# Two-layer transformer trunk with latent, sparse and dilated attention plus routed experts

A Trainium2 kernel in Tile, and a series of changes to it. Each change is traced through the code, then its result is given.

For each of two layers the kernel projects the input with float32r weights split into high and low parts, runs an indexed sparse attention, a three-group dilated attention and a latent attention, and then routes tokens to 32 experts. Weight chunks stream through `slots` tag `U` and the `raw` tile, the PE accumulates into four PSUM tags of two banks each, the vector and scalar engines evacuate them, and gpsimd helps to normalise and rotate. Tiles of pool `at` share the tags `u`, `G` and `V`, while `ring` hands out 512-column pieces of `uc[0]` and `uc[1]`: four of kind `P` and five of kind `PT`. Deferred transposes wait in the Python list `pend`, which is emptied after the second `project` of each chunk from 3 to 8. The tile framework records each read and write and inserts the semaphores, and a tile receives its slot at its first write.

## The inputs

The reference program's inputs, by name, type and shape:

~~~text
x: float32 [1, 512, 1024]
positions: int32 [1, 512]
w_in: float32 [2, 1024, 3400]
mla_q_norm: float32 [2, 256]
mla_kv_norm: float32 [2, 128]
mla_w_uq: float32 [2, 256, 768]
mla_w_ukv: float32 [2, 128, 1024]
w_o: float32 [2, 1024, 1024]
ln1_g: float32 [2, 1024]
ln1_b: float32 [2, 1024]
router_group_w: float32 [2, 1024, 4]
router_group_b: float32 [2, 4]
router_expert_w: float32 [2, 4, 1024, 8]
router_expert_b: float32 [2, 4, 8]
expert_w_gate: float32 [2, 4, 8, 1024, 256]
expert_w_up: float32 [2, 4, 8, 1024, 256]
expert_w_down: float32 [2, 4, 8, 256, 1024]
ln2_g: float32 [2, 1024]
ln2_b: float32 [2, 1024]
~~~

## The kernel

This version passes the check below. Parts that the changes do not touch are left out, as marked.

~~~python
import numpy as np
from contextlib import ExitStack
import concourse.bass as bass
import concourse.tile as tile
from concourse import mybir
F32 = mybir.dt.float32
F32R = mybir.dt.float32r
BF = mybir.dt.bfloat16
I32 = mybir.dt.int32
AF = mybir.ActivationFunctionType
OP = mybir.AluOpType
AX = mybir.AxisListType
D, S, DEPTH = 1024, 512, 2
NT = S // 128
NK = D // 128
ALPHA = (2.0 * DEPTH) ** 0.25
LN_EPS, RMS_EPS = 1e-5, 1e-6
NEG = -1e30
TAKEN = -3e38
MLA_H, IDX_H, TOP_K = 8, 8, 128
MLA_SCALE, HEAD_SCALE, IDX_SCALE = 96.0 ** -0.5, 0.125, 32.0 ** -0.5 * 8.0 ** -0.5
NE, FH, CAP = 32, 256, 64
MAX_ITEMS = 16
UNIT = 3072
C1, C2, C3 = 6.25, 0.03125, 2016.0 * 2.0 ** -20
C4 = float(2 * np.pi - C1 - C2 - C3)
ROUND = 12582912.0
_W = dict(prev=128, mod4=128, tri=128, ident=128, causal=128, slot=128, freq=28, far=7, cand=8, exp=32, item=16, row=4)
# ... lines 29 to 32 left out
NCONST, KEPT = _n, 384
# ... lines 34 to 37 left out
    def put(name, v):
        c[:, CO[name][0]:CO[name][1]] = v
# ... lines 40 to 53 left out
def trunk(tc, a, out, dbg=None):
    nc = tc.nc
    V, A, G, PE, SP = nc.vector, nc.scalar, nc.gpsimd, nc.tensor, nc.sync
    dbg = dbg or {}
    es = ExitStack()
    with es:
        cp = es.enter_context(tc.tile_pool(name="cp", bufs=1))
        small = es.enter_context(tc.tile_pool(name="small", bufs=2))
        slots = es.enter_context(tc.tile_pool(name="slots", bufs=4))
        raws = es.enter_context(tc.tile_pool(name="raws", bufs=1))
        ums = es.enter_context(tc.tile_pool(name="ums", bufs=3))
        xhp = es.enter_context(tc.tile_pool(name="xhp", bufs=1))
        ps = es.enter_context(tc.tile_pool(name="ps", bufs=2, space=bass.MemoryType.PSUM))
        dr = es.enter_context(tc.tile_pool(name="dr", bufs=2, space=bass.MemoryType.DRAM))
        def bank(tag):
            return ps.tile([128, 512], F32, name=tag, tag=tag)
        turn = {}
        def copy(o, i, key="c", pattern="AV", scale=None):
            n = turn.get(key, 0)
            turn[key] = n + 1
# ... lines 74 to 80 left out
        def mm(o, l, r, start, stop):
            PE.matmul(o, l, r, start=start, stop=stop, skip_group_check=True)
        def warm(n):
            t = bank("o")
            for _ in range(n):
                mm(t, identb, bfc[:, 0:4].rearrange("p a b -> p (a b)"), True, True)
        cst = cp.tile([128, NCONST - KEPT], F32, name="cst")
        def cc(name):
            return cst[:, CO[name][0] - KEPT:CO[name][1] - KEPT]
        ident = cc("ident")
        bfc = cp.tile([128, 6, 128], BF, name="bfc")
        identb, prevb, causalb, mod4b, trib, onesb = (bfc[:, j] for j in range(6))
        posi = cp.tile([128, 2, NT], I32, name="posi")
        cosT = cp.tile([128, 2, NT, 28], F32, name="cosT")
        sinT = cp.tile([128, 2, NT, 28], F32, name="sinT")
        mhalf = cp.tile([128, 1], F32, name="mhalf")
        onesf = cp.tile([128, 128], F32, name="onesf")
        def setup():
            masks = carve(ring("P"), 0, [3, 128])
            SP.dma_start(cst, a["consts"][:, KEPT:])
            SP.dma_start(masks, a["consts"][:, 0:KEPT].rearrange("p (a b) -> p a b", a=3))
            SP.dma_start(posi, a["pos"])
            V.tensor_copy(bfc[:, 0], ident)
            V.tensor_copy(bfc[:, 2], cc("causal"))
            for j, m in enumerate((1, 3, 4)):
                V.tensor_copy(bfc[:, m], masks[:, j])
            V.memset(bfc[:, 5], 1.0)
            V.memset(mhalf, -0.5)
            V.memset(onesf, 1.0)
            posf = small.tile([128, 2, NT], F32, name="posf", tag="rr", bufs=8)
            V.tensor_copy(posf, posi)
            ang = small.tile([128, 8, 28], F32, name="ang", tag="pm", bufs=1)
            V.tensor_tensor(ang, posf.rearrange("p a b -> p (a b)").unsqueeze(2).to_broadcast([128, 8, 28]),
                            cc("freq").unsqueeze(1).to_broadcast([128, 8, 28]), OP.mult)
            n = small.tile([128, 8, 28], F32, name="n", tag="sel4", bufs=1)
            V.tensor_scalar(n, ang, float(1.0 / (2 * np.pi)), ROUND, op0=OP.mult, op1=OP.add)
            V.tensor_scalar(n, n, ROUND, None, op0=OP.subtract)
            for c in (C1, C2, C3, C4):
                V.scalar_tensor_tensor(ang, n, -c, ang, op0=OP.mult, op1=OP.add)
            pi = 3.1415925
            V.tensor_scalar(ang, ang, pi, -pi, op0=OP.min, op1=OP.max)
            A.activation(sinT.rearrange("p a b f -> p (a b) f"), ang, AF.Sin)
            V.scalar_tensor_tensor(n, ang, -1.0, ang, op0=OP.mult, op1=OP.max)
            V.tensor_scalar(n, n, -1.0, float(np.pi / 2), op0=OP.mult, op1=OP.add)
            A.activation(cosT.rearrange("p a b f -> p (a b) f"), n, AF.Sin)
        FR = {"m": (0, 16), "h": (16, 24), "i": (24, 28)}
        def rope(pool, x, order, kind, eng):
            H = x.shape[2]
            f0, f1 = FR[kind]
            h = f1 - f0
            x1, x2 = x[:, :, :, 0:h], x[:, :, :, h:2 * h]
            sh = [128, NT, H, h]
            c = cosT[:, order, :, f0:f1].unsqueeze(2).to_broadcast(sh)
            s = sinT[:, order, :, f0:f1].unsqueeze(2).to_broadcast(sh)
            t = pool.tile([128, 2, NT, H, h], F32, name="rt", tag="rt")
            eng.tensor_tensor(t[:, 0], x1, s, OP.mult)
            eng.tensor_tensor(t[:, 1], x2, s, OP.mult)
            eng.tensor_tensor(x1, x1, c, OP.mult)
            eng.tensor_tensor(x2, x2, c, OP.mult)
            eng.tensor_tensor(x1, x1, t[:, 1], OP.subtract)
            eng.tensor_tensor(x2, x2, t[:, 0], OP.add)
        wsp = {"n": 0, "r": 0}
        RAW = {}
        def raw_room():
            RAW[0] = raws.tile([128, UNIT], F32, name="raw", tag="raw")
        def carve(t, c, shape, dt=F32):
            n = int(np.prod(shape))
            v = t[:, c:c + n] if dt != BF else t[:, c:c + n // 2]
            v = v if dt == F32 else v.bitcast(dt)
            return v if len(shape) == 1 else v.rearrange("p (a b) -> p a b", a=shape[0])
        def pair_unit(pool, tag, bufs, nk, n):
            t = pool.tile([128, 2, nk, n], F32R, name=tag, tag=tag, bufs=bufs)
            return [(t, k) for k in range(nk)]
        def pair_units(n):
            return pair_unit(slots, "U", 4, 4, n) + pair_unit(slots, "U", 4, 4, n)
        def load_quarter(w, src, q, n, lo_on="VG"):
            t, k = w[2 * q]
            r = carve(RAW[0], 768 * (wsp["r"] % 4), [2, n])
            wsp["r"] += 1
            SP.dma_start(r, src[:, 2 * q:2 * q + 2, :])
            hi, lo = t[:, 0, k:k + 2, :], t[:, 1, k:k + 2, :]
            A.activation(hi, r, AF.Copy)
            e = G if lo_on[wsp["n"] % len(lo_on)] == "G" else V
            wsp["n"] += 1
            e.tensor_tensor(lo, r, hi.bitcast(F32), OP.subtract)
        def load_pair(src, n, lo_on="VG", w=None):
            w = w or pair_units(n)
            for q in range(4):
                load_quarter(w, src, q, n, lo_on)
            return w
        def split(hi, lo, x, e_hi="A", e_lo="V"):
            if e_hi == "A":
                A.activation(hi, x, AF.Copy)
            else:
                V.tensor_copy(hi, x)
            (V if e_lo == "V" else G).tensor_tensor(lo, x, hi.bitcast(F32), OP.subtract)
        def mm3(acc, xh, xl, w, c0, c1):
            for k in range(NK):
                t, j = w[k]
                wh, wl = t[:, 0, j, c0:c1], t[:, 1, j, c0:c1]
                mm(acc, xh(k), wh, k == 0, False)
                mm(acc, xh(k), wl, False, False)
                mm(acc, xl(k), wh, False, k == NK - 1)
        XH = {}
        chunks = [("w_in0", 328)] + [("w_in1", 384)] * 8
        def w_in_src(l, c):
            return a["w_in0"][l] if c == 0 else a["w_in1"][l, c - 1]
        pw = {}
        def norm_scale(st, eps):
            mv = small.tile([128, 5], F32, name="mv", tag="mv", bufs=4)
            V.bn_aggr(mv[:, 0:2], st.rearrange("p a b -> p (a b)"))
            V.tensor_scalar(mv[:, 1:2], mv[:, 1:2], eps, None, op0=OP.add)
            pw[0] = G.tensor_tensor(mv[:, 2:3], mv[:, 1:2], mhalf, OP.pow)
            V.tensor_scalar(mv[:, 3:4], mv[:, 2:3], -1.0, None, op0=OP.mult)
            return mv
        def norm_rows(z, eps):
            st = small.tile([128, 2, 6], F32, name="bst", tag="bst", bufs=4)
            for h in range(2):
                V.bn_stats(st[:, h], z[:, 512 * h:512 * h + 512])
            return norm_scale(st, eps)
        Wc = {}
        res_dram = None
        for l in range(DEPTH):
            attn = tc.tile_pool(name=f"attn{l}", bufs=1, reuse_waits="tile")
            at = attn.__enter__()
            vC = at.tile([128, 3, NT, 256], F32, name="vC", tag="V")
            ua, uc = ums.tile([128, UNIT], F32, name="ua", tag="Um"), [ums.tile([128, UNIT], F32, name=f"uc{j}", tag="Um") for j in range(2)]
            nring = {"P": 0, "PT": 0}
            def ring(kind, shape=(512,)):
                j = nring[kind] % (4 if kind == "P" else 5) + (0 if kind == "P" else 4)
                nring[kind] += 1
                return carve(uc[j // 6], 512 * (j % 6), list(shape))
            if l == 0:
                raw_room()
                xh = xhp.tile([128, 2, NK, S], F32R, name="xh", tag="xh")
                Wc[0, 0] = pair_units(328)
                for h in range(4):
                    load_quarter(Wc[0, 0], w_in_src(0, 0), h, 328, "G")
                    xr = at.tile([128, 2, S], F32, name="u", tag="u" if h < 3 else "G", bufs=3)
                    SP.dma_start(xr, a["xT"][:, 2 * h:2 * h + 2, :])
                    split(xh[:, 0, 2 * h:2 * h + 2], xh[:, 1, 2 * h:2 * h + 2], xr, "V", "V")
                XH[0] = xh
                Wc[0, 1] = load_pair(w_in_src(0, 1), 384)
            xh = XH[l]
            def stationary(i, perm):
                c = slice(i, None, 4) if perm else slice(128 * i, 128 * i + 128)
                return (lambda k: xh[:, 0, k, c]), (lambda k: xh[:, 1, k, c])
            def evac(acc, i, dests, key="p"):
                for (c0, c1, f) in dests:
                    copy(f(i), acc[:, c0:c1], key)
            def project(c, i, dests, perm=0):
                n = chunks[c][1]
                acc = bank("acc")
                xhi, xlo = stationary(i, perm)
                mm3(acc[:, :n], xhi, xlo, Wc[l, c], 0, n)
                evac(acc, i, dests)
            def load(c):
                if c < 9:
                    Wc[l, c] = load_pair(w_in_src(l, c), chunks[c][1])
            def transposes(dst, blocks, rows, scale=None, pattern="AV"):
                t = bank("T")
                for j, b in enumerate(blocks):
                    PE.transpose(t[:rows, 128 * j:128 * j + 128], b, ident)
                copy(dst, t[:rows, :128 * len(blocks)], "t", pattern, scale)
            def tokens(x, c0, c1):
                return [x[:, i, c0:c1] for i in range(NT)]
            load(2)
            if l == 0:
                setup()
            u = at.tile([128, NT, 328], F32, name="u", tag="u", bufs=3)
            u1 = at.tile([128, NT, 384], F32, name="u", tag="u", bufs=3)
            vB = carve(ua, 2048, [NT, 64])
            d0 = [(0, 328, lambda i: u[:, i, :])]
            d1_ = [(0, 320, lambda i: u1[:, i, 0:320]), (320, 384, lambda i: vB[:, i, :])]
            if l == 0:
                accs = [bank("acc"), bank("acc"), bank("o"), bank("o")]
                for k in range(NK):
                    t, j = Wc[l, 0][k]
                    wh, wl = t[:, 0, j], t[:, 1, j]
                    for i in range(NT):
                        xhi, xlo = stationary(i, 0)
                        mm(accs[i][:, :328], xhi(k), wh, k == 0, False)
                        mm(accs[i][:, :328], xhi(k), wl, False, False)
                        mm(accs[i][:, :328], xlo(k), wh, False, k == NK - 1)
                for i in range(NT):
                    evac(accs[i], i, d0)
# ... lines 267 to 272 left out
            ui = u[:, :, 0:288].rearrange("p t (h d) -> p t h d", h=9)
            rope(at, ui, 0, "i", V)
            rope(at, u[:, :, 288:320].unsqueeze(2), 0, "m", G)
            wi = at.tile([128, NT, IDX_H], F32, name="wi")
            V.tensor_scalar(wi, u[:, :, 320:328], IDX_SCALE, None, op0=OP.mult)
            rope(at, u1[:, :, 0:320].rearrange("p t (h d) -> p t h d", h=5), 0, "h", G)
            G.tensor_copy(u1[:, :, 320:384], u1[:, :, 256:320])
            load(3)
            lv = cp.tile([128, 2, NK, 2], F32, name="lv", tag="lv", bufs=2)
            SP.dma_start(lv, a["ln_cols"][l])
            nrm = cp.tile([128, 3], F32, name="nrm", tag="nrm", bufs=2)
            SP.dma_start(nrm, a["norms"][l])
            rw = cp.tile([128, NK, 36], F32, name="rw", tag="rw")
            SP.dma_start(rw, a["rw"][l])
            rb = cp.tile([128, 36], F32, name="rb", tag="rb")
            SP.dma_start(rb, a["rb"][l:l + 1, :].to_broadcast([128, 36]))
            y2 = dr.tile([S, D], F32, name="y2", tag="y2")
            zero = ring("P")
            G.memset(zero, 0.0)
            for r in range(NT):
                for h in range(2):
                    SP.dma_start(y2.rearrange("(p r) d -> p r d", r=NT)[:, r, 512 * h:512 * h + 512], zero)
            u2 = at.tile([128, NT, 384], F32, name="u", tag="u", bufs=3)
            d2_ = [(0, 384, lambda i: u2[:, i, :])]
            for i in range(2):
                project(2, i, d2_)
            kpe = carve(ua, 1536, [S])
            kTs = at.tile([128, S], F32R, name="kTs")
            qTa = at.tile([128, 2, 8, 128], F32R, name="qTa", tag="G", bufs=3)
            qTb = at.tile([128, 8, 128], F32R, name="qTb", tag="G", bufs=3)
            qTs = {1: qTa[:, 0], 2: qTa[:, 1], 3: qTb}
            acc_t, sel = {}, {}
            def idx_transposes(i):
                st = at.tile([128, 9, 4, 32], F32R, name="st", tag="G", bufs=3)
                q, k = ui[:, i, 0:8].unsqueeze(2).to_broadcast([128, 8, 2, 32]), ui[:, i, 8:9].to_broadcast([128, 2, 32])
                V.tensor_copy(st[:, 8, 0:2], k)
                V.tensor_tensor(st[:, 8, 2:4], k, st[:, 8, 0:2].bitcast(F32), OP.subtract)
                if i:
                    V.tensor_copy(st[:, 0:8, 0::2], q)
                    V.tensor_tensor(st[:, 0:8, 1::2], q, st[:, 0:8, 0::2].bitcast(F32), OP.subtract)
                t = bank("T")
                PE.transpose(t[:, 0:128], st[:, 8].rearrange("p a b -> p (a b)").bitcast(F32), ident)
                copy(kTs[:, 128 * i:128 * i + 128], t[:, 0:128], "t")
                if i:
                    for g in range(2):
                        t = bank("T")
                        for j in range(4):
                            PE.transpose(t[:, 128 * j:128 * j + 128],
                                         st[:, 4 * g + j].rearrange("p a b -> p (a b)").bitcast(F32), ident)
                        copy(qTs[i][:, 4 * g:4 * g + 4].rearrange("p a b -> p (a b)"), t, "t")
            def idx_scores(i):
                n = 128 * (i + 1)
                sc = ring("PT")
                acc_t[i] = sc
                G.memset(sc[:, 0:128 * i], 0.0)
                G.tensor_copy(sc[:, 128 * i:n], cc("causal"))
                for h in range(IDX_H):
                    s = bank("S" if h % 2 else "o")
                    mm(s[:, :n], qTs[i][:, h], kTs[:, :n], True, True)
                    r = ring("P")
                    A.activation(r[:, :n], s[:, :n], AF.Relu)
                    V.scalar_tensor_tensor(sc[:, :n], r[:, :n], wi[:, i, h:h + 1], sc[:, :n], op0=OP.mult, op1=OP.add)
            def choose():
                for r in range(TOP_K // 8):
                    for i in range(1, NT):
                        n = 128 * (i + 1)
                        m8 = small.tile([128, 8], F32, name="m8", tag="m8", bufs=4)
# ... lines 340 to 347 left out
            def step(n):
                for _ in range(n):
                    next(chooser, None)
# ... lines 351 to 354 left out
            idx_transposes(3)
            t = bank("T")
            for i in range(NT):
                PE.transpose(t[:96, 128 * i:128 * i + 128], u[:, i, 224:320], ident)
# ... lines 359 to 362 left out
            load(4)
            qB = carve(ua, 0, [2, S])
            kB = carve(ua, 1024, [S])
            for p in range(2):
                transposes(qB[:, p], tokens(u1, 128 * p, 128 * p + 128), 128, HEAD_SCALE)
            transposes(kB, tokens(u1, 256, 384), 128)
            cT = carve(uc[1], 1536, [3, S])
            def latent():
                ss = small.tile([128, NT, 2], F32, name="ss", tag="ss")
                for i in range(NT):
                    for j, (c0, c1) in enumerate(((0, 256), (256, 384))):
                        sq = ring("P", (256,))
                        A.activation(sq[:, :c1 - c0], u2[:, i, c0:c1], AF.Square, accum_out=ss[:, i, j:j + 1])
                V.tensor_scalar(ss[:, :, 0], ss[:, :, 0], 1.0 / 256, RMS_EPS, op0=OP.mult, op1=OP.add)
                V.tensor_scalar(ss[:, :, 1], ss[:, :, 1], 1.0 / 128, RMS_EPS, op0=OP.mult, op1=OP.add)
                G.tensor_tensor(ss, ss, mhalf.unsqueeze(1).to_broadcast([128, NT, 2]), OP.pow)
                for i in range(NT):
                    A.activation(u2[:, i, 0:256], u2[:, i, 0:256], AF.Copy, scale=ss[:, i, 0:1])
                    A.activation(u2[:, i, 256:384], u2[:, i, 256:384], AF.Copy, scale=ss[:, i, 1:2])
            def latent_transposes():
                for j in range(3):
                    transposes(cT[:, j], tokens(u2, 128 * j, 128 * j + 128), 128, nrm[:, j:j + 1])
            latent()
            qkC = []
            pend = []
            for g in range(3):
                perm = 1 if g else 0
                qk = at.tile([128, 4, S], F32, name="qk", tag="G", bufs=3)
                qkC.append(qk)
                for half in range(2):
                    c = 3 + 2 * g + half
                    load(c + 2)
                    if half == 0:
                        w = at.tile([128, NT, 384], F32, name="u", tag="u", bufs=3)
                        dests = [(0, 384, lambda i, w=w: w[:, i, :])]
                    else:
                        w = ring("PT", (NT, 128))
                        dests = [(0, 128, lambda i, w=w: w[:, i, :]), (128, 384, lambda i, g=g: vC[:, g, i, :])]
                    for i in range(NT):
                        project(c, i, dests, perm)
                        if i == 1:
                            while pend:
                                pend.pop(0)()
                        step(1)
                    H = 6 if half == 0 else 2
                    rope(at, w.rearrange("p t (h d) -> p t h d", h=H), perm, "h", G)
                    for p in range(3 if half == 0 else 1):
                        def post(qk=qk, w=w, p=p, j=p if half == 0 else 3):
                            transposes(qk[:, j], tokens(w, 128 * p, 128 * p + 128), 128, HEAD_SCALE if j < 2 else None)
                        pend.append(post)
                    if half == 0 and g == 0:
                        pend.append(latent_transposes)
            step(99)
            Wo = [load_pair(a["w_o0"][l, 0], 384)]
            EW = {}
            units = {"n": 0, "m": None}
            def unit(kind, name):
                pool, tag, bufs = dict(U=(slots, "U", 4), A=(ums, "Um", 3), R=(raws, "raw", 1), m=(units["m"], "m", 2))[kind]
                return pool.tile([128, UNIT], F32, name=name, tag=tag, bufs=bufs)
            def load_units(src):
                ws = []
                for u in range(2):
                    n = units["n"]
                    units["n"] += 1
                    ws.append(unit("UUAAARUUmm"[n % 10] if n < 2 * NE else "m", "w"))
                    SP.dma_start(ws[u], src(u))
                return ws
            def load_expert(e):
                EW[e] = load_units(lambda u: a["w_e"][l, e, u])
            load_expert(0)
            dp = xhp.tile([128, 2 * NK * S], F32, name="dp", tag="xh")
            stC = small.tile([128, 3, NT, 2, 4], F32, name="stC", tag="stC", bufs=1)
            def pblk(g, i, h):
                if g == 0:
                    if i == 0:
                        return dp[:, 128 * h:128 * h + 128]
                    o = 512 + 1024 * (i - 1) + 256 * h
                    return dp[:, o:o + 256]
                o = 3584 + 2048 * (g - 1) + 512 * i + 128 * h
                return dp[:, o:o + 128]
            def headT(t, p, h):
                return t[64 * (h % 2):64 * (h % 2) + 64, p + h // 2]
            def dil_unit(i, parts, m, keys):
                k0, n = keys
                s = bank(("S", "acc", "o")[turn.get("dil", 0) % 3])
                turn["dil"] = turn.get("dil", 0) + 1
                w = n * len(parts)
                mm(s[:, :w], identb, m, True, False)
                for j, (g, h) in enumerate(parts):
                    mm(s[:, n * j:n * j + n], headT(qkC[g], 0, h)[:, 128 * i:128 * i + 128],
                       headT(qkC[g], 2, h)[:, k0:k0 + n], False, True)
                gs, h0 = sorted({g for g, _ in parts}), parts[0][1]
                V.tensor_reduce(out=stC[:, gs[0]:gs[-1] + 1, i, 0, h0::2],
                                in_=s[:, :w].rearrange("p (g h k) -> p g h k", g=len(gs), h=2), op=OP.max, axis=AX.X, negate=True)
                for j, (g, h) in enumerate(parts):
                    A.activation(pblk(g, i, h), s[:, n * j:n * j + n], AF.Exp, bias=stC[:, g, i, 0, h:h + 1],
                                 accum_out=stC[:, g, i, 1, h:h + 1])
            m0 = causalb.unsqueeze(1).to_broadcast([128, 2, 128])
            m1 = bfc[:, 1:3].unsqueeze(1).to_broadcast([128, 2, 2, 128])
            m12 = bfc[:, 2:4].unsqueeze(2).to_broadcast([128, 2, 2, 128])
# ... lines 463 to 465 left out
                        dil_unit(i, [(0, f), (0, f + 2)], m1, (128 * (i - 1), 256))
                    else:
                        dil_unit(0, [(0, f), (0, f + 2)], m0, (0, 128))
            while pend:
                pend.pop(0)()
            for i in range(NT):
                for f in range(2):
                    dil_unit(i, [(1, f), (1, f + 2), (2, f), (2, f + 2)], m12, (128 * i, 128))
            d1 = dr.tile([S, 2, 8], F32, name="d1", tag="d1")
            for g in (1, 2):
                SP.dma_start(d1[:, g - 1].rearrange("(p r) c -> p r c", r=NT), stC[:, g].rearrange("p r a h -> p r (a h)"))
            stN = small.tile([128, NT, 2, 8], F32, name="stN", tag="stN", bufs=1)
            SP.dma_start(stN, d1.rearrange("(t p) g c -> p t g c", p=128))
            wt = small.tile([128, 5, NT, 4], F32, name="wt", tag="wt", bufs=1)
            wp = small.tile([128, NT, 2, 4], F32, name="wp", tag="wp", bufs=1)
            def dil_weights():
                negs = [stC[:, 0, :, 0, :], stN[:, :, 0, 0:4], stN[:, :, 1, 0:4]]
                sums = [stC[:, 0, :, 1, :], stN[:, :, 0, 4:8], stN[:, :, 1, 4:8]]
                V.tensor_tensor(wt[:, 3], negs[0], negs[1], OP.min)
                V.tensor_tensor(wt[:, 3], wt[:, 3], negs[2], OP.min)
                for g in range(3):
                    V.tensor_tensor(wt[:, g], wt[:, 3], negs[g], OP.subtract)
                A.activation(wt[:, 0:3], wt[:, 0:3], AF.Exp)
                V.tensor_tensor(wt[:, 3], wt[:, 0], sums[0], OP.mult)
# ... lines 490 to 493 left out
                wb = small.tile([128, NT, 2, 4], F32, name="wb", tag="wb", bufs=1)
# ... lines 495 to 497 left out
                d2 = dr.tile([S, 2, 4], F32, name="d2", tag="d2")
                SP.dma_start(d2.rearrange("(t p) g c -> p t g c", p=128), wb)
                SP.dma_start(wp, d2.rearrange("(p r) g c -> p r g c", r=NT))
            stages = []
            def turn_no():
                turn["sc"] = turn.get("sc", 0) + 1
                return turn["sc"]
            def run_stages():
                n = len(stages)
                for t in range(n + 2):
                    for s in (0, 2, 1):
                        if 0 <= t - s < n:
                            stages[t - s][s]()
                stages.clear()
            def nothing():
                pass
            def attention(heads, qT, kT, v, i_mask, units, finish):
                os_ = {}
                for i in range(NT):
                    n = 128 * (i + 1)
                    PT = {}
                    us = units(i)
                    for hs in us:
                        def scores(i=i, n=n, hs=hs, PT=PT):
                            nh = len(hs)
                            s = bank("S" if turn_no() % 2 else "acc")
                            for j, h in enumerate(hs):
                                mm(s[:, n * j:n * j + n], qT(h)[:, 128 * i:128 * i + 128], kT(h)[:, :n], True, False)
                                i_mask(i, s[:, n * j:n * j + n])
                            sv = s[:, :n * nh].rearrange("p (h k) -> p h k", h=nh)
                            st = small.tile([128, 3, 2], F32, name="st4", tag="st4", bufs=6)
                            V.tensor_reduce(out=st[:, 0, :nh], in_=sv, op=OP.max, axis=AX.X, negate=True)
                            pt = ring("P")
                            for j, h in enumerate(hs):
                                A.activation(pt[:, n * j:n * j + n], s[:, n * j:n * j + n], AF.Exp, bias=st[:, 0, j:j + 1],
                                             accum_out=st[:, 1, j:j + 1])
                            V.reciprocal(st[:, 2, :nh], st[:, 1, :nh])
                            for j, h in enumerate(hs):
                                V.tensor_scalar(pt[:, n * j:n * j + n], pt[:, n * j:n * j + n], st[:, 2, j:j + 1], None,
                                                op0=OP.mult)
                            PT[hs] = pt
                        def turn_(i=i, n=n, hs=hs, PT=PT):
                            pt = PT[hs]
                            for j, h in enumerate(hs):
                                PT[h] = ring("PT")
                                transposes(PT[h][:, :n], [pt[:, n * j + 128 * b:n * j + 128 * b + 128] for b in range(i + 1)],
                                           128, None, "AAV")
                        def values(i=i, PT=PT):
                            if not os_:
                                for p in range(heads // 2):
                                    os_[p] = bank("o")
                            for j in range(i + 1):
                                for h in range(heads):
                                    r = 64 * (h % 2)
                                    mm(os_[h // 2][r:r + 64, 128 * i:128 * i + 128], v(h, j), PT[h][:, 128 * j:128 * j + 128],
                                       j == 0, j == i)
                            if i == NT - 1:
                                for p in range(heads // 2):
                                    finish(os_[p], p)
                        stages.append((scores, turn_, values if hs == us[-1] else nothing))
            def dsa_mask(i, s):
                mm(s, identb, sel[i] if i else causalb, False, True)
            def mla_mask(i, s):
                mm(s[:, 128 * i:128 * i + 128], identb, causalb, False, True)
            oB = at.tile([128, 2, S], F32, name="oB", tag="u", bufs=3)
            attention(4, lambda h: qB[64 * (h % 2):64 * (h % 2) + 64, h // 2], lambda h: kB[64 * (h % 2):64 * (h % 2) + 64, :],
                      lambda h, j: vB[:, j, :], dsa_mask,
                      lambda i: [(0, 2), (1, 3)] if i < 2 else [(h,) for h in range(4)],
                      lambda o, p: A.activation(oB[:, p], o, AF.Copy))
            stages.insert(5, (dil_weights, nothing, nothing))
            oC = at.tile([128, 2, S], F32, name="oC", tag="u", bufs=3)
            for p in range(2):
                ob = {}
                for i in range(NT):
                    PT = {}
                    nb = 2 if i else 1
                    def scaled(p=p, i=i):
                        for h in (2 * p, 2 * p + 1):
                            V.tensor_scalar(pblk(0, i, h), pblk(0, i, h), wt[:, 0, i, h:h + 1], None, op0=OP.mult)
                            for g in (1, 2):
                                V.tensor_scalar(pblk(g, i, h), pblk(g, i, h), wp[:, i, g - 1, h:h + 1], None, op0=OP.mult)
                    def turn_(p=p, i=i, PT=PT, nb=nb):
                        for h in (2 * p, 2 * p + 1):
                            PT[h] = ring("PT")
                            blocks = [pblk(0, i, h)[:, 128 * b:128 * b + 128] for b in range(nb)]
                            blocks += [pblk(1, i, h), pblk(2, i, h)]
                            transposes(PT[h][:, :128 * len(blocks)], blocks, 128, None, "AAV")
# ... lines 585 to 602 left out
            OH = {}
            def finish(o, pair):
                split(OH[0][:, 0, pair], OH[0][:, 1, pair], o)
            def outputs():
                OH[0] = xhp.tile([128, 2, NK, S], F32R, name="oh", tag="xh")
                for p in range(2):
                    split(OH[0][:, 0, 4 + p], OH[0][:, 1, 4 + p], oB[:, p])
                    split(OH[0][:, 0, 6 + p], OH[0][:, 1, 6 + p], oC[:, p])
            vA = at.tile([128, NT, 512], F32, name="vA", tag="V")
            QK = {}
            def latent_v():
                wuv = ring("PT")
                SP.dma_start(wuv, a["w_uv"][l])
                for i in range(NT):
                    t = bank("acc")
                    mm(t, cT[:, 2, 128 * i:128 * i + 128], wuv, True, True)
                    copy(vA[:, i], t, "va")
            def latent_qk(p):
                wq = at.tile([128, 2, 192], F32, name="wq", tag="wq", bufs=2)
                SP.dma_start(wq, a["w_uq"][l, p])
                wk = at.tile([128, 128], F32, name="wk", tag="wk", bufs=2)
                SP.dma_start(wk, a["w_uk"][l, p])
                uq = at.tile([128, NT, 2, 96], F32, name="uq", tag="u", bufs=3)
# ... lines 626 to 631 left out
                qk = QK[p] = at.tile([128, 4, S], F32, name="qk", tag="G", bufs=3)
# ... lines 633 to 638 left out
            def latent_qT(p, uq):
                for h in range(2):
                    transposes(QK[p][:96, h], tokens(uq[:, :, h], 0, 96), 96, MLA_SCALE)
            UQ = {}
            def prepare(p):
                return ((lambda: UQ.update({p: latent_qk(p)})), nothing, (lambda: latent_qT(p, UQ[p])))
# ... lines 645 to 655 left out
            Lg = small.tile([128, NT, 36], F32, name="Lg", tag="Lg", bufs=1)
            rwg = cp.tile([128, NK, 36], F32, name="rwg", tag="rwg")
# ... lines 658 to 664 left out
            rsum = small.tile([128, 36], F32, name="rsum", tag="rsum", bufs=1)
            V.tensor_copy(rsum, t[:, 64:100])
            yn, zT, bst = {}, {}, {}
            def out_proj(i, c, c0, c1):
                acc = bank("acc")
                mm3(acc[:, :c1 - c0], lambda k: oh[:, 0, k, 128 * i:128 * i + 128],
                    lambda k: oh[:, 1, k, 128 * i:128 * i + 128], Wo[c], 0, c1 - c0)
                V.scalar_tensor_tensor(yn[i][:, c0:c1], yn[i][:, c0:c1], ALPHA, acc[:, :c1 - c0],
                                       op0=OP.mult, op1=OP.add)
            def zt(i, k0, k1):
                z = yn[i]
                transposes(zT[i][:, k0:k1].rearrange("p a b -> p (a b)"), [z[:, 128 * k:128 * k + 128] for k in range(k0, k1)], 128)
            w1 = pair_unit(at, "V", 1, 4, 384) + pair_unit(at, "u", 3, 2, 384) + pair_unit(at, "u", 3, 2, 384)
            for i in range(NT):
                if i % 2 == 0:
                    yg = at.tile([128, 2, D], F32, name="yn", tag="G", bufs=3)
# ... lines 681 to 687 left out
            for i in range(NT):
                out_proj(i, 1, 384, 768)
                bst[i] = small.tile([128, 2, 6], F32, name="bst", tag="bst", bufs=4)
                V.bn_stats(bst[i][:, 0], yn[i][:, 0:512])
                if i == 0:
                    zg = at.tile([128, 2, NK, 128], F32, name="zg", tag="G", bufs=3)
                zT[i] = zg[:, i] if i < 2 else at.tile([128, NK, 128], F32, name="zT", tag="u", bufs=3)
# ... lines 695 to 697 left out
            for i in range(NT):
# ... lines 699 to 709 left out
                lt = small.tile([128, 36], F32, name="lt", tag="lt")
                V.scalar_tensor_tensor(lt, rsum, mv[:, 0:1], t[:, :36], op0=OP.mult, op1=OP.subtract)
                V.scalar_tensor_tensor(Lg[:, i], lt, mv[:, 3:4], rb, op0=OP.mult, op1=OP.add)
                V.tensor_tensor(mv[:, 4:5], mv[:, 0:1], mv[:, 3:4], OP.mult)
                e1 = A.activation(z, z, AF.Identity, scale=mv[:, 2:3], bias=mv[:, 4:5])
            yh = xhp.tile([128, 2, NT, D], F32R, name="yh", tag="xh")
            with tc.issue_after(e1.ins), tc.issue_after(pw[0].ins):
# ... lines 717 to 719 left out
            moe = tc.tile_pool(name=f"moe{l}", bufs=1, reuse_waits="tile")
            mo = moe.__enter__()
            def sm(shape, name, dt=F32):
                return small.tile([128] + shape, dt, name=name, tag=name, bufs=1)
# ... lines 724 to 734 left out
            pe_ = sm([NT, 4], "pe_")
            V.tensor_tensor(pe_, Lg[:, :, 0:4], gm.unsqueeze(2).to_broadcast([128, NT, 4]), OP.subtract)
            A.activation(pe_, pe_, AF.Exp)
            ptop = sm([NT], "ptop")
# ... lines 739 to 748 left out
            sel_ = small.tile([128, NT, 8, 4], F32, name="sel_", tag="pm", bufs=1)
            hot = sm([NT, 8], "hot")
            gb = ghot.unsqueeze(2).to_broadcast([128, NT, 8, 4])
            V.tensor_tensor(hot, hot1, hot2, OP.add)
            V.tensor_tensor(sel_, gb, hot.unsqueeze(3).to_broadcast([128, NT, 8, 4]), OP.mult)
            warm(24)
            selb = small.tile([128, NT, NE], BF, name="selb", tag="selb", bufs=1)
            sf = sel_.rearrange("p t e g -> p t (e g)")
            V.tensor_copy(selb, sf)
            pos = bank("S")
            for i in range(NT):
                for j in range(i):
                    mm(pos[:, NE * i:NE * i + NE], onesb, selb[:, j], j == 0, False)
                mm(pos[:, NE * i:NE * i + NE], trib, selb[:, i], i == 0, True)
            for j in range(NT):
                mm(pos[:, 128:128 + NE], onesb, selb[:, j], j == 0, j == NT - 1)
            warm(10)
            posm = sm([NT, NE], "posm")
            V.scalar_tensor_tensor(posm, pos[:, 0:128].rearrange("p (t e) -> p t e", t=NT), 1.0, sf, op0=OP.add, op1=OP.mult)
            V.tensor_scalar(posm, posm, -1.0, None, op0=OP.add)
            V.tensor_tensor(m2, m2, m1, OP.subtract)
            A.activation(m2, m2, AF.Exp)
            V.scalar_tensor_tensor(ptop, m2, 1.0, ptop, op0=OP.add, op1=OP.mult)
# ... lines 772 to 776 left out
            wt_ = small.tile([128, NT, 8, 4], F32, name="wt_", tag="sel4", bufs=1)
# ... lines 778 to 781 left out
            V.tensor_copy(tok[:, :, 1], wt_)
            V.tensor_tensor(tok[:, :, 2], wt_, tok[:, :, 1].bitcast(F32), OP.subtract)
            last_on = {}
            units["m"] = mo
            def gate_up(w, k):
                return w[0][:, 512 * k:512 * k + 512] if k < 6 else w[1][:, 512 * (k - 6):512 * (k - 6) + 512]
            def down(w, f, n):
                c = 1024 + 1024 * f + 512 * n
                return w[1][:, c:c + 512]
            def gather(P, n, xg):
                for k in range(NK):
                    if k * n % 512 == 0:
                        acc, c = bank("acc"), 0
                    for i in range(NT):
                        for t in range(2):
                            mm(acc[:, c:c + n], yh[:, t, i, 128 * k:128 * k + 128], P[:, i], i == 0 and t == 0,
                               i == NT - 1 and t == 1)
                    c += n
                    if k % 2:
                        A.activation(xg[:, k], acc[:, c - n:c], AF.Identity, scale=lv[:, 0, k, 0:1], bias=lv[:, 0, k, 1:2])
                    else:
                        V.tensor_scalar(xg[:, k], acc[:, c - n:c], lv[:, 0, k, 0:1], lv[:, 0, k, 1:2], op0=OP.mult, op1=OP.add)
            def slot_rows(rv):
                r = small.tile([128, 1], F32, name="rr", tag="rr", bufs=8)
                ri = small.tile([128, 1], I32, name="ri", tag="ri", bufs=8)
                V.tensor_scalar(r, rv[:, 0:1], 0.5, 4096.0, op0=OP.is_lt, op1=OP.mult)
                V.scalar_tensor_tensor(ri, rv[:, 0:1], -1.0, r, op0=OP.add, op1=OP.add)
                V.tensor_tensor(rv[:, 1:2], rv[:, 1:2], rv[:, 2:3], OP.add)
                return ri, rv[:, 1:2]
            def experts(xg, s0, w, halves, rows):
# ... lines 812 to 815 left out
                h = mo.tile([128, FH], F32, name="h", tag="h", bufs=2)
                A.activation(h, gu[:, 0:FH], AF.Silu)
                V.tensor_tensor(h, h, gu[:, FH:2 * FH], OP.mult)
                hT = mo.tile([128, 2, 128], F32, name="hT", tag="hT", bufs=2)
                transposes(hT.rearrange("p a b -> p (a b)"), [h[:, 0:128], h[:, 128:256]], 128)
                y = mo.tile([128, D], F32, name="y", tag="y", bufs=2)
# ... lines 822 to 830 left out
            AHEAD = 5
            for e in range(3, AHEAD):
                load_expert(e)
            XG = {}
            def batch(b):
                P = mo.tile([128, NT, 4, CAP], F32R, name="oneh", tag="oneh", bufs=2)
# ... lines 837 to 840 left out
                xg = mo.tile([128, NK, 4 * CAP], F32, name="xg", tag="xg", bufs=2)
                gather(Pf, 4 * CAP, xg)
                ris = []
                for q in range(2):
# ... lines 845 to 848 left out
                    rv = small.tile([128, 3], F32, name="rv", tag="rv", bufs=8)
# ... lines 850 to 856 left out
            over = mo.tile([128, 7, NE], F32, name="over", tag="h", bufs=2)
# ... lines 858 to 869 left out
            it = mo.tile([128, MAX_ITEMS, NE], F32, name="it", tag="oneh", bufs=2)
# ... lines 871 to 879 left out
            res = []
            def row_vectors(kind, j, scale):
                v = carve(unit(kind, "gb"), 0, [2, D])
                for b in range(2):
# ... lines 884 to 889 left out
            def residual():
                r2 = mo.tile([128, 2, D], F32, name="res2", tag="xg", bufs=2)
                res.extend([r2[:, 0], r2[:, 1]])
                for i in range(2):
                    res.append(mo.tile([128, D], F32, name="res1", tag="oneh", bufs=2))
# ... lines 895 to 900 left out
            def overflow():
                n_items = nc.values_load(eidi[0:1, MAX_ITEMS:MAX_ITEMS + 1], min_val=0, max_val=MAX_ITEMS)
                with tc.For_i(0, n_items) as item:
                    er = SP.value_load(eidi[0:1, bass.ds(item, 1)], min_val=0, max_val=NE - 1)
                    w = load_units(lambda u: a["w_e"][l, bass.ds(er, 1), u].rearrange("o p f -> p (o f)"))
                    h16 = small.tile([128, 2, MAX_ITEMS], F32, name="h16", tag="h16", bufs=1)
                    V.tensor_scalar(h16[:, 0], cc("item"), ctr[:, 0:1], None, op0=OP.is_equal)
                    V.tensor_tensor(h16[:, 0], h16[:, 0], eid, OP.mult)
                    cur = small.tile([128, 4], F32, name="cur", tag="cur", bufs=1)
                    V.tensor_reduce(out=cur[:, 0:1], in_=h16[:, 0], op=OP.add, axis=AX.X)
                    h32 = small.tile([128, 2, NE], F32, name="h32", tag="h32", bufs=1)
# ... lines 912 to 917 left out
                    pm = small.tile([128, 2, NT, NE], F32, name="pm", tag="pm", bufs=1)
# ... lines 919 to 922 left out
                    pr = small.tile([128, 2, NT], F32, name="pr", tag="pr", bufs=1)
                    V.tensor_reduce(out=pr, in_=pm, op=OP.add, axis=AX.X)
                    V.tensor_scalar(pr[:, 0], pr[:, 0], -1.0, cur[:, 3:4], op0=OP.add, op1=OP.add)
                    rd = small.tile([128, NT, 4], F32R, name="rd", tag="rd", bufs=1)
# ... lines 927 to 930 left out
                    P = mo.tile([128, NT, 128], F32R, name="oneh", tag="xg", bufs=2)
                    for i in range(NT):
                        V.tensor_scalar(P[:, i], cc("slot"), pr[:, 0, i:i + 1], None, op0=OP.is_equal)
                    xg = mo.tile([128, NK, 128], F32, name="xgi", tag="y", bufs=2)
# ... lines 935 to 938 left out
                    rv = small.tile([128, 3], F32, name="rv", tag="rv", bufs=8)
# ... lines 940 to 962 left out
            if not last:
                warm(20)
                XH[l + 1] = xhp.tile([128, 2, NK, S], F32R, name="xh", tag="xh")
                res_dram = dr.tile([S, D], F32, name="res_dram", tag="res_dram")
# ... lines 967 to 999 left out
def layout(x, positions, w_in, mla_q_norm, mla_kv_norm, mla_w_uq, mla_w_ukv, w_o, ln1_g, ln1_b,
           router_group_w, router_group_b, router_expert_w, router_expert_b,
           expert_w_gate, expert_w_up, expert_w_down, ln2_g, ln2_b):
    L = DEPTH
# ... lines 1004 to 1017 left out
    def rows(w):
        return w.reshape(L, -1, 128, w.shape[-1]).transpose(0, 2, 1, 3)
# ... lines 1020 to 1033 left out
    def ex(w, k):
        return w.reshape(L, 4, 8, k, 128, -1).transpose(0, 2, 1, 4, 3, 5)
# ... lines 1036 to 1039 left out
def kernel(**inputs):
# ... lines 1041 to 1044 left out
    aps = {k: nc.dram_tensor(k, v.shape, mybir.dt.from_np(v.dtype), kind="ExternalInput").ap() for k, v in arrays.items()}
    o = nc.dram_tensor("out", (1, S, D), F32, kind="ExternalOutput").ap()
# ... lines 1047 to 1051 left out
~~~

## The check

Each version is built for the chip and then run in the instruction-level simulator with its race detector on. The run must end, and the outputs must be finite and agree with the reference within bounds. A version can fail by a data race (a PSUM bank conflict among them), a semaphore race, a deadlock, NaN or inf, wrong values, a read of memory that it has not written, or a refusal by the build. The simulator fills memory that was never written with NaN and refuses most reads of bytes that still belong to an earlier tile. Tile gives a tile its slot at its first write; tiles of one tag take their slots in the order in which the code first writes them, while other ready work may be reordered; a deadlock over slots is found when the kernel is built.

## Change 1, to the kernel above

~~~diff
--- before.py
+++ after.py
@@ -215,9 +215,9 @@
                 xh = xhp.tile([128, 2, NK, S], F32R, name="xh", tag="xh")
                 Wc[0, 0] = pair_units(328)
                 for h in range(4):
+                    xr = at.tile([128, 2, S], F32, name="u", tag="u", bufs=3)
+                    A.dma_start(xr, a["xT"][:, 2 * h:2 * h + 2, :])
                     load_quarter(Wc[0, 0], w_in_src(0, 0), h, 328, "G")
-                    xr = at.tile([128, 2, S], F32, name="u", tag="u" if h < 3 else "G", bufs=3)
-                    SP.dma_start(xr, a["xT"][:, 2 * h:2 * h + 2, :])
                     split(xh[:, 0, 2 * h:2 * h + 2], xh[:, 1, 2 * h:2 * h + 2], xr, "V", "V")
                 XH[0] = xh
                 Wc[0, 1] = load_pair(w_in_src(0, 1), 384)
~~~

The change issues each `xr` load from the scalar queue ahead of `load_quarter`, and gives all four `xr` tiles tag `u` instead of placing the last under `G`. Two things are to be checked: whether the fourth `xr` gets a `u` slot only after the first `split` has read it without a cyclic wait, and whether later `u` and `G` tiles still obtain their slots in code order.

`split` with `"V", "V"` puts two vector instructions on each `xr`: the copy into `hi` and the subtraction into `lo`. They read `xr` and write `xh`, the first occupant of its slot. `load_quarter` with `"G"` puts its copy on the scalar engine and its subtraction on gpsimd. Tag `u` has `bufs=3`, so the fourth `A.dma_start` waits for the first split. That split needs only the first `xr`, issued at the head of the scalar queue, and nothing queued behind the waiting load. The wait points backwards and closes no circle.

Layer 0's `u` order is four `xr`, then `u`, `u1`, `u2`. `u` is first written by `evac(accs[i], i, d0)`, after matmuls over `k` 0 to 7. Split `h` writes `k` 2h and 2h+1, so all four splits have ended by then and three slots are empty for three tiles. Under `G` the sequence loses its first member, whose only reader was a split; `st`, `qTa` and `qTb` keep their order with one predecessor fewer.

Verdict: it passes the check.

Result: the version passed the check.

## Change 2, to the kernel above

~~~diff
--- before.py
+++ after.py
@@ -377,14 +377,14 @@
                 V.tensor_scalar(ss[:, :, 1], ss[:, :, 1], 1.0 / 128, RMS_EPS, op0=OP.mult, op1=OP.add)
                 G.tensor_tensor(ss, ss, mhalf.unsqueeze(1).to_broadcast([128, NT, 2]), OP.pow)
                 for i in range(NT):
-                    A.activation(u2[:, i, 0:256], u2[:, i, 0:256], AF.Copy, scale=ss[:, i, 0:1])
-                    A.activation(u2[:, i, 256:384], u2[:, i, 256:384], AF.Copy, scale=ss[:, i, 1:2])
+                    V.tensor_scalar(u2[:, i, 0:256], u2[:, i, 0:256], ss[:, i, 0:1], None, op0=OP.mult)
+                    V.tensor_scalar(u2[:, i, 256:384], u2[:, i, 256:384], ss[:, i, 1:2], None, op0=OP.mult)
             def latent_transposes():
                 for j in range(3):
                     transposes(cT[:, j], tokens(u2, 128 * j, 128 * j + 128), 128, nrm[:, j:j + 1])
             latent()
             qkC = []
-            pend = []
+            pend = [latent_transposes]
             for g in range(3):
                 perm = 1 if g else 0
                 qk = at.tile([128, 4, S], F32, name="qk", tag="G", bufs=3)
~~~

The change scales `u2` in `latent` with vector-engine multiplies instead of scalar-engine copies, and starts `pend` with `latent_transposes`, so it is queued first. Two things are to be checked: whether `latent_transposes` reads `u2` only after every in-place scaling by `ss`, and whether the `cT` columns of `uc[1]` overlap no `ring` piece still in use when they are written.

`latent()` is called before `qkC = []` and issues eight `V.tensor_scalar` instructions on `u2`, two for each of four `i`, each with `ss` as a per-partition scalar that gpsimd's `OP.pow` finished. The first entry of `pend` is popped inside chunk 3 after `project` with `i == 1`, and the entry appended at `half == 0 and g == 0` is popped inside chunk 4. No line between writes `u2`, so both calls transpose the same scaled rows, and the PE reads wait for the vector writes. The Trainium skill ("ScalarE: Activation LUTs") gives an ACTIVATE as `func(scale * in + bias)`, so a Copy with a scale is the same product.

`ring` gives `P` the indices 0 to 3 and `PT` the indices 4 to 8, at column `512 * (j % 6)` of `uc[j // 6]`. Only 6, 7 and 8 fall in `uc[1]`, at columns 0 to 1535. `cT` begins at column 1536 and ends at 3071, so neither call touches a ring piece. The second call rewrites equal values before `latent_v` is even defined.

Verdict: it passes the check.

Result: the version passed the check.

## Change 3, on top of change 2

~~~diff
--- before.py
+++ after.py
@@ -215,13 +215,22 @@
                 xh = xhp.tile([128, 2, NK, S], F32R, name="xh", tag="xh")
                 Wc[0, 0] = pair_units(328)
                 for h in range(4):
+                    xr = at.tile([128, 2, S], F32, name="u", tag="u", bufs=3)
+                    A.dma_start(xr, a["xT"][:, 2 * h:2 * h + 2, :])
                     load_quarter(Wc[0, 0], w_in_src(0, 0), h, 328, "G")
-                    xr = at.tile([128, 2, S], F32, name="u", tag="u" if h < 3 else "G", bufs=3)
-                    SP.dma_start(xr, a["xT"][:, 2 * h:2 * h + 2, :])
                     split(xh[:, 0, 2 * h:2 * h + 2], xh[:, 1, 2 * h:2 * h + 2], xr, "V", "V")
                 XH[0] = xh
                 Wc[0, 1] = load_pair(w_in_src(0, 1), 384)
+                setup()
             xh = XH[l]
+            lv = cp.tile([128, 2, NK, 2], F32, name="lv", tag="lv", bufs=2)
+            A.dma_start(lv, a["ln_cols"][l])
+            nrm = cp.tile([128, 3], F32, name="nrm", tag="nrm", bufs=2)
+            A.dma_start(nrm, a["norms"][l])
+            rw = cp.tile([128, NK, 36], F32, name="rw", tag="rw")
+            A.dma_start(rw, a["rw"][l])
+            rb = cp.tile([128, 36], F32, name="rb", tag="rb")
+            A.dma_start(rb, a["rb"][l:l + 1, :].to_broadcast([128, 36]))
             def stationary(i, perm):
                 c = slice(i, None, 4) if perm else slice(128 * i, 128 * i + 128)
                 return (lambda k: xh[:, 0, k, c]), (lambda k: xh[:, 1, k, c])
@@ -245,8 +254,12 @@
             def tokens(x, c0, c1):
                 return [x[:, i, c0:c1] for i in range(NT)]
             load(2)
-            if l == 0:
-                setup()
+            y2 = dr.tile([S, D], F32, name="y2", tag="y2")
+            zero = ring("P")
+            G.memset(zero, 0.0)
+            for r in range(NT):
+                for h in range(2):
+                    SP.dma_start(y2.rearrange("(p r) d -> p r d", r=NT)[:, r, 512 * h:512 * h + 512], zero)
             u = at.tile([128, NT, 328], F32, name="u", tag="u", bufs=3)
             u1 = at.tile([128, NT, 384], F32, name="u", tag="u", bufs=3)
             vB = carve(ua, 2048, [NT, 64])
@@ -278,20 +291,6 @@
             rope(at, u1[:, :, 0:320].rearrange("p t (h d) -> p t h d", h=5), 0, "h", G)
             G.tensor_copy(u1[:, :, 320:384], u1[:, :, 256:320])
             load(3)
-            lv = cp.tile([128, 2, NK, 2], F32, name="lv", tag="lv", bufs=2)
-            SP.dma_start(lv, a["ln_cols"][l])
-            nrm = cp.tile([128, 3], F32, name="nrm", tag="nrm", bufs=2)
-            SP.dma_start(nrm, a["norms"][l])
-            rw = cp.tile([128, NK, 36], F32, name="rw", tag="rw")
-            SP.dma_start(rw, a["rw"][l])
-            rb = cp.tile([128, 36], F32, name="rb", tag="rb")
-            SP.dma_start(rb, a["rb"][l:l + 1, :].to_broadcast([128, 36]))
-            y2 = dr.tile([S, D], F32, name="y2", tag="y2")
-            zero = ring("P")
-            G.memset(zero, 0.0)
-            for r in range(NT):
-                for h in range(2):
-                    SP.dma_start(y2.rearrange("(p r) d -> p r d", r=NT)[:, r, 512 * h:512 * h + 512], zero)
             u2 = at.tile([128, NT, 384], F32, name="u", tag="u", bufs=3)
             d2_ = [(0, 384, lambda i: u2[:, i, :])]
             for i in range(2):
@@ -327,7 +326,7 @@
                 G.memset(sc[:, 0:128 * i], 0.0)
                 G.tensor_copy(sc[:, 128 * i:n], cc("causal"))
                 for h in range(IDX_H):
-                    s = bank("S" if h % 2 else "o")
+                    s = bank("S")
                     mm(s[:, :n], qTs[i][:, h], kTs[:, :n], True, True)
                     r = ring("P")
                     A.activation(r[:, :n], s[:, :n], AF.Relu)
@@ -410,8 +409,6 @@
                         def post(qk=qk, w=w, p=p, j=p if half == 0 else 3):
                             transposes(qk[:, j], tokens(w, 128 * p, 128 * p + 128), 128, HEAD_SCALE if j < 2 else None)
                         pend.append(post)
-                    if half == 0 and g == 0:
-                        pend.append(latent_transposes)
             step(99)
             Wo = [load_pair(a["w_o0"][l, 0], 384)]
             EW = {}
@@ -444,8 +441,7 @@
                 return t[64 * (h % 2):64 * (h % 2) + 64, p + h // 2]
             def dil_unit(i, parts, m, keys):
                 k0, n = keys
-                s = bank(("S", "acc", "o")[turn.get("dil", 0) % 3])
-                turn["dil"] = turn.get("dil", 0) + 1
+                s = bank("S")
                 w = n * len(parts)
                 mm(s[:, :w], identb, m, True, False)
                 for j, (g, h) in enumerate(parts):
@@ -499,9 +495,6 @@
                 SP.dma_start(d2.rearrange("(t p) g c -> p t g c", p=128), wb)
                 SP.dma_start(wp, d2.rearrange("(p r) g c -> p r g c", r=NT))
             stages = []
-            def turn_no():
-                turn["sc"] = turn.get("sc", 0) + 1
-                return turn["sc"]
             def run_stages():
                 n = len(stages)
                 for t in range(n + 2):
@@ -520,7 +513,7 @@
                     for hs in us:
                         def scores(i=i, n=n, hs=hs, PT=PT):
                             nh = len(hs)
-                            s = bank("S" if turn_no() % 2 else "acc")
+                            s = bank("S")
                             for j, h in enumerate(hs):
                                 mm(s[:, n * j:n * j + n], qT(h)[:, 128 * i:128 * i + 128], kT(h)[:, :n], True, False)
                                 i_mask(i, s[:, n * j:n * j + n])
@@ -751,7 +744,6 @@
             gb = ghot.unsqueeze(2).to_broadcast([128, NT, 8, 4])
             V.tensor_tensor(hot, hot1, hot2, OP.add)
             V.tensor_tensor(sel_, gb, hot.unsqueeze(3).to_broadcast([128, NT, 8, 4]), OP.mult)
-            warm(24)
             selb = small.tile([128, NT, NE], BF, name="selb", tag="selb", bufs=1)
             sf = sel_.rearrange("p t e g -> p t (e g)")
             V.tensor_copy(selb, sf)
@@ -762,7 +754,6 @@
                 mm(pos[:, NE * i:NE * i + NE], trib, selb[:, i], i == 0, True)
             for j in range(NT):
                 mm(pos[:, 128:128 + NE], onesb, selb[:, j], j == 0, j == NT - 1)
-            warm(10)
             posm = sm([NT, NE], "posm")
             V.scalar_tensor_tensor(posm, pos[:, 0:128].rearrange("p (t e) -> p t e", t=NT), 1.0, sf, op0=OP.add, op1=OP.mult)
             V.tensor_scalar(posm, posm, -1.0, None, op0=OP.add)
~~~

The change moves `setup`, the per-layer parameter loads and the `y2` zeroing earlier, issues `xr` and parameter loads from the scalar queue, uses bank `S` alone for scores, and drops two `warm` calls and the second queuing of `latent_transposes`. Two things are to be checked: whether the reordered first writes of `u` and `Um` tiles leave no cyclic slot wait, and whether `cT` is still completely written before its readers.

Layer 0's fourth `xr` waits for the first `split`, which needs only the first `xr`, issued ahead of it; `u` is written after matmuls that consumed all four splits. Pool `ums` has three `Um` slots, and layer 0 makes `ua`, `uc[0]` and `uc[1]`, each into an empty one. In layer 1 the moved `G.memset(zero, 0.0)` puts `uc[0]` before `ua`. The slots it waits for belong to layer 0, such as expert weights of kind `A`, whose readers use no layer 1 value. All waits run backwards.

Two `S` buffers also suffice: `idx_scores`, `dil_unit` and `scores` each issue the readers of their bank before another `S` bank is written. The bank inside `warm` is local to it, so dropping two calls removes no value.

`pend` begins as `[latent_transposes]`, popped in chunk 3 at `i == 1`, after `latent()` scaled `u2`. Its three copies of 512 columns fill columns 1536 to 3071 of `uc[1]`; ring pieces end at 1535. The dropped append only repeated that from an unchanged `u2`, so `latent_v` and any other later reader find a full `cT`.

Verdict: it passes the check.

Result: the version passed the check.

## Change 4, on top of change 2

~~~diff
--- before.py
+++ after.py
@@ -327,7 +327,7 @@
                 G.memset(sc[:, 0:128 * i], 0.0)
                 G.tensor_copy(sc[:, 128 * i:n], cc("causal"))
                 for h in range(IDX_H):
-                    s = bank("S" if h % 2 else "o")
+                    s = bank("S")
                     mm(s[:, :n], qTs[i][:, h], kTs[:, :n], True, True)
                     r = ring("P")
                     A.activation(r[:, :n], s[:, :n], AF.Relu)
@@ -384,7 +384,7 @@
                     transposes(cT[:, j], tokens(u2, 128 * j, 128 * j + 128), 128, nrm[:, j:j + 1])
             latent()
             qkC = []
-            pend = [latent_transposes]
+            pend = []
             for g in range(3):
                 perm = 1 if g else 0
                 qk = at.tile([128, 4, S], F32, name="qk", tag="G", bufs=3)
~~~

The change takes every score bank in `idx_scores` from tag `S` and starts `pend` as an empty list. Two things are to be checked: whether the two `S` buffers are each released by the `Relu` read before a later head's matmul writes them, and whether all of `cT` is written before `latent_v` and `latent_qk` read it.

Tag `S` has two buffers, and `idx_scores` takes one for each of eight heads. The bank is written by one matmul of at most 512 float32 columns and read once, by the `AF.Relu` activation into `r`. Head h+2 takes the buffer of head h, so its matmul waits for the `Relu` of head h. That `Relu` needs its own matmul and a `P` piece; four pieces exist, so it also waits for the vector multiply-add of head h−4. Every such wait points to a lower head or to code further up, and a bank is never overwritten before its read.

The lines `if half == 0 and g == 0:` and `pend.append(latent_transposes)` still stand in the version it starts from. After chunk 3 `pend` holds three `post` entries and then `latent_transposes`; all four are popped in chunk 4 after `project` with `i == 1`. `u2` was scaled by `latent()` before the loop, and the next `w` of tag `u` is first written in chunk 5. The call fills columns 1536 to 3071 of `uc[1]`, outside the ring, before the code of `latent_v` and `latent_qk`.

Verdict: it passes the check.

Result: the version passed the check.

## Change 5, on top of change 3

~~~diff
--- before.py
+++ after.py
@@ -441,7 +441,8 @@
                 return t[64 * (h % 2):64 * (h % 2) + 64, p + h // 2]
             def dil_unit(i, parts, m, keys):
                 k0, n = keys
-                s = bank("S")
+                s = bank(("S", "acc", "o")[turn.get("dil", 0) % 3])
+                turn["dil"] = turn.get("dil", 0) + 1
                 w = n * len(parts)
                 mm(s[:, :w], identb, m, True, False)
                 for j, (g, h) in enumerate(parts):
@@ -452,7 +453,7 @@
                                 in_=s[:, :w].rearrange("p (g h k) -> p g h k", g=len(gs), h=2), op=OP.max, axis=AX.X, negate=True)
                 for j, (g, h) in enumerate(parts):
                     A.activation(pblk(g, i, h), s[:, n * j:n * j + n], AF.Exp, bias=stC[:, g, i, 0, h:h + 1],
-                                 accum_out=stC[:, g, i, 1, h:h + 1])
+                                 accum_out=None if g else stC[:, g, i, 1, h:h + 1])
             m0 = causalb.unsqueeze(1).to_broadcast([128, 2, 128])
             m1 = bfc[:, 1:3].unsqueeze(1).to_broadcast([128, 2, 2, 128])
             m12 = bfc[:, 2:4].unsqueeze(2).to_broadcast([128, 2, 2, 128])
@@ -462,6 +463,14 @@
                         dil_unit(i, [(0, f), (0, f + 2)], m1, (128 * (i - 1), 256))
                     else:
                         dil_unit(0, [(0, f), (0, f + 2)], m0, (0, 128))
+            q2 = at.tile([128, 4, S], F32R, name="q2", tag="G", bufs=3)
+            k2 = at.tile([128, 2, S], F32R, name="k2", tag="u", bufs=3)
+            G.tensor_copy(k2[:, 0], kB)
+            G.tensor_tensor(k2[:, 1], kB, k2[:, 0].bitcast(F32), OP.subtract)
+            for f in range(2):
+                hi, lo = slice(64 * f, 64 * f + 64), slice(64 - 64 * f, 128 - 64 * f)
+                A.activation(q2[hi, f::2], qB[hi], AF.Copy)
+                G.tensor_tensor(q2[lo, f::2], qB[hi], q2[hi, f::2].bitcast(F32), OP.subtract)
             while pend:
                 pend.pop(0)()
             for i in range(NT):
~~~

The change rotates `dil_unit` over three bank tags, passes `accum_out` only for group 0, and fills new tiles `q2` and `k2` from `qB` and `kB`. Two things are to be checked: whether `q2` and `k2` take `G` and `u` slots whose earlier tiles have had their last use, and whether every `stC` element sent to `d1` and read through `stN` in `dil_weights` has been written.

The three `G` slots hold the three `qkC` tiles when `q2` is made. The group 0 units just above it are the last to read `qkC[0]`; the units that follow name groups 1 and 2. `q2` therefore waits for matmuls earlier in the code and takes that slot. The `w` tiles of tag `u` were read by `post` entries, those of chunk 7 being popped in chunk 8, so `k2` finds a slot too. `qB` and `kB` lie in `ua`, apart from both.

`stC` is `[128, 3, NT, 2, 4]`. Index 0 of the fourth axis is written by `V.tensor_reduce`, and index 1 by `accum_out`. With `None if g else` the second writer exists only for group 0, so 4 times 4 sums stay without a writer in each of groups 1 and 2. The loop `for g in (1, 2):` then sends `stC[:, g]` to `d1` as 4 times 8 values per partition. In layer 0 the transfer for group 1 already reads 16 values per partition that were never written. A chip would suffer as well: `dil_weights` takes them from `stN` columns 4 to 7 as `sums`.

Verdict: it reads memory that it has not written, or goes out of bounds.

Result: the version read memory that it had not written, or went out of bounds.

~~~text
RuntimeError: Attempt to read data for sbuf tensor stC_1773 (id: 128) accessed memory that's partially uninitialized
~~~

## Change 6, to the kernel above

~~~diff
--- before.py
+++ after.py
@@ -410,8 +410,6 @@
                         def post(qk=qk, w=w, p=p, j=p if half == 0 else 3):
                             transposes(qk[:, j], tokens(w, 128 * p, 128 * p + 128), 128, HEAD_SCALE if j < 2 else None)
                         pend.append(post)
-                    if half == 0 and g == 0:
-                        pend.append(latent_transposes)
             step(99)
             Wo = [load_pair(a["w_o0"][l, 0], 384)]
             EW = {}
~~~

The change deletes the two lines that append `latent_transposes` to `pend` after the first half of group 0. Two things are to be checked: whether `cT` holds the transposed, normalised `u2` before `latent_v` and `latent_qk` read it, and whether the remaining `post` entries in `pend` still run before `dil_unit` reads the `qkC` blocks they write.

`cT = carve(uc[1], 1536, [3, S])` is a view of columns 1536 to 3071, and `latent_transposes` is the function that copies the transposed `u2` into it. `pend = []` starts empty, and in the loop over `g` the deleted line was what queued that function; the appends that remain are all `post`. `latent()` still scales `u2`, but nothing moves it on. `ring` cannot fill the gap, since its pieces 6, 7 and 8 occupy only columns 0 to 1535 of `uc[1]`. In layer 0 `uc[1]` is the first occupant of its slot. `latent_v` nevertheless issues `mm(t, cT[:, 2, 128 * i:128 * i + 128], wuv, True, True)`, over columns 2560 to 3071.

The `post` entries are unharmed. Those of chunks 3 to 7 are popped in the next chunk at `i == 1`, and that of chunk 8 by the `while pend:` loop, ahead of the units for groups 1 and 2. The read of `cT` therefore meets memory that was never written; a chip would multiply stale bytes into `vA`.

Verdict: it reads memory that it has not written, or goes out of bounds.

Result: the version read memory that it had not written, or went out of bounds.

~~~text
RuntimeError: Attempt to read data for sbuf tensor uc1_91 (id: 16) accessed memory that's uninitialized
~~~
